# A change to a kernel

A Trainium2 kernel in Tile. Each change is traced through the code before it is run; then its result is given, and at the end why.

## The inputs

From the reference program:

~~~python
D_MODEL = 1024
BATCH = 1
SEQ = 128
DEPTH = 2
DEC_BATCH = 1
DEC_SEQ = 512
PAST_LEN = 256
GRID_W = 64
HEAD_DIM = 64
A_HEADS = 8
A_KV_HEADS = 2
A_REP = A_HEADS // A_KV_HEADS
A_WIDTH = A_HEADS * HEAD_DIM
A_KV_WIDTH = A_KV_HEADS * HEAD_DIM
Q_BLOCK = 128
ROPE_THETA = 10000.0
B_HEADS = 4
B_DK = 32
B_DV = 64
B_QK_WIDTH = B_HEADS * B_DK
B_WIDTH = B_HEADS * B_DV
GATE_RANK = 16
GATE_TAU = 16.0
C_HEADS = 4
C_DK = 64
C_DV = 64
C_QK_WIDTH = C_HEADS * C_DK
C_WIDTH = C_HEADS * C_DV
CONV_WIDTH = 5
CONV_CH = 2 * C_QK_WIDTH + C_WIDTH
CHUNK = 64
N_DIR = 2
MIX_WIDTH = A_WIDTH + B_WIDTH + C_WIDTH
D_FF = -(-(8 * D_MODEL) // (3 * 256)) * 256
PROJ_SIZES = (A_WIDTH, A_KV_WIDTH, A_KV_WIDTH,
              B_QK_WIDTH, B_QK_WIDTH, B_WIDTH, B_WIDTH, N_DIR * GATE_RANK,
              C_QK_WIDTH, C_QK_WIDTH, C_WIDTH, C_WIDTH, N_DIR * C_HEADS, N_DIR * C_HEADS)
PROJ_WIDTH = sum(PROJ_SIZES)
EPS = 1e-6
kernel_name = 'hybrid_dit_gqa_gla_deltanet_step'
def setup_inputs(seed: int = 0) -> dict:
    key = jax.random.key(seed)
    ks = jax.random.split(key, 26)
    f32 = jnp.float32
    def nrm(k, shape, s):
        return jax.random.normal(k, shape, f32) * s
    dt = jnp.exp(jax.random.uniform(ks[18], (DEPTH, N_DIR, C_HEADS), f32,
                                    math.log(1e-3), math.log(1e-1)))
    return {
        'x_prompt': nrm(ks[0], (BATCH, SEQ, D_MODEL), 1.0),
        'x_sample': nrm(ks[1], (DEC_BATCH, DEC_SEQ, D_MODEL), 1.0),
        'cache_k': nrm(ks[3], (DEC_BATCH, DEPTH, PAST_LEN, A_KV_HEADS, HEAD_DIM), 1.0),
        'cache_v': nrm(ks[4], (DEC_BATCH, DEPTH, PAST_LEN, A_KV_HEADS, HEAD_DIM), 1.0),
        'state_gla': nrm(ks[5], (DEC_BATCH, DEPTH, N_DIR, B_HEADS, B_DK, B_DV), 0.3),
        'state_delta': nrm(ks[6], (DEC_BATCH, DEPTH, N_DIR, C_HEADS, C_DK, C_DV), 0.3),
        'c': nrm(ks[2], (DEC_BATCH, D_MODEL), 1.0),
        'c_ctx': nrm(ks[7], (D_MODEL,), 1.0),
        'w_mod': nrm(ks[8], (DEPTH, D_MODEL, 6 * D_MODEL), D_MODEL ** -0.5),
        'b_mod': nrm(ks[9], (DEPTH, 6 * D_MODEL), 0.02),
        'norm_gains': 1.0 + nrm(ks[10], (DEPTH, 4, D_MODEL), 0.05),
        'w_in': nrm(ks[11], (DEPTH, D_MODEL, PROJ_WIDTH), D_MODEL ** -0.5),
        'qk_gain': 1.0 + nrm(ks[12], (DEPTH, 2, HEAD_DIM), 0.05),
        'w_gla_gate': nrm(ks[13], (DEPTH, N_DIR, GATE_RANK, B_QK_WIDTH), GATE_RANK ** -0.5),
        'b_gla_gate': nrm(ks[14], (DEPTH, N_DIR, B_QK_WIDTH), 0.1),
        'gla_norm': 1.0 + nrm(ks[15], (DEPTH, B_DV), 0.05),
        'conv_w': nrm(ks[16], (DEPTH, CONV_WIDTH, CONV_CH), CONV_WIDTH ** -0.5),
        'a_log': jnp.log(jax.random.uniform(ks[17], (DEPTH, N_DIR, C_HEADS), f32, 1.0, 16.0)),
        'dt_bias': dt + jnp.log(-jnp.expm1(-dt)),
        'delta_norm': 1.0 + nrm(ks[19], (DEPTH, C_DV), 0.05),
        'w_out': nrm(ks[20], (DEPTH, MIX_WIDTH, D_MODEL), MIX_WIDTH ** -0.5),
        'w_gate': nrm(ks[21], (DEPTH, D_MODEL, D_FF), D_MODEL ** -0.5),
        'w_up': nrm(ks[22], (DEPTH, D_MODEL, D_FF), D_MODEL ** -0.5),
        'w_down': nrm(ks[23], (DEPTH, D_FF, D_MODEL), D_FF ** -0.5),
    }
def setup_inputs(seed=0):
    import zlib
    import numpy as np
    out = dict(_drawn_inputs(seed))
    spreads = {}
    factors = {'state_gla': 8.0}
    for name, (base, spread) in spreads.items():
        noise = np.random.default_rng([zlib.crc32(name.encode()), seed]).standard_normal(out[name].shape)
        drawn = base * np.exp(spread * noise) if base else spread * noise
        out[name] = __import__('jax').numpy.asarray(drawn.astype(out[name].dtype))
    for name, factor in factors.items():
        out[name] = (out[name] * factor).astype(out[name].dtype)
    return out
~~~

## The kernel

This version passes the check below. Parts that the changes do not touch are left out, as marked.

~~~python
from contextlib import ExitStack
import numpy as np
import concourse.bass as bass
import concourse.tile as tile
from concourse import mybir
from concourse._compat import with_exitstack
F32 = mybir.dt.float32
F32R = mybir.dt.float32r
AF = mybir.ActivationFunctionType
ALU = mybir.AluOpType
AX = mybir.AxisListType
PSUM = bass.MemoryType.PSUM
D = 1024
DEPTH = 2
TCTX, TLAT = 128, 512
T = TCTX + TLAT
NT = T // 128
NCH = T // 64
KD = D // 128
HALF = T // 2
DFF = 2816
NFF = DFF // 128
PW = 2608
EPS = 1e-6
GRID_W = 64
OFF = dict(qa=0, ka=512, va=640, qb=768, kb=896, vb=1024, rb=1280, gcode=1536,
           qc=1568, kc=1824, vc=2080, gc=2336, bcac=2592)
C_ID, C_ONES, C_B64, C_TRI = 0, 128, 256, 384
C_TRIS, C_NEG, C_GM, C_ONE = 640, 768, 896, 960
C_SEL = 964
C_W = 966
# ... lines 32 to 67 left out
def _ap(base, off, dims):
    return bass.AP(base.tensor, base.offset + off, [list(base.ap[0])] + [list(x) for x in dims])
@with_exitstack
def tile_hybrid_dit(ctx: ExitStack, tc: tile.TileContext, I: dict, O: dict):
    nc = tc.nc
    PE, ACT, DVE, POOL, SP = nc.tensor, nc.scalar, nc.vector, nc.gpsimd, nc.sync
    cpool = ctx.enter_context(tc.tile_pool(name="cpool", bufs=1))
    npool = ctx.enter_context(tc.tile_pool(name="npool", bufs=2))
    gpool = ctx.enter_context(tc.tile_pool(name="gpool", bufs=1))
    def g20(i, dt, name):
        return gpool.tile([128, KD, T], dt, tag=f"g{i}", name=name)
# ... lines 79 to 81 left out
    def open_pool(key, name, side):
        st = ExitStack()
        pools[key] = (st, st.enter_context(tc.tile_pool(name=name, bufs=1, side=side, reuse_waits="tile")))
    def close_pool(key):
        pools.pop(key)[0].close()
    def P_(key):
        return pools[key][1]
    aspill = [nc.dram_tensor(f"aspill{l}", (6, 128, T), F32, kind="Internal").ap() for l in range(DEPTH)]
    gspill = [nc.dram_tensor(f"gspill{l}", (4, 128, T), F32, kind="Internal").ap() for l in range(DEPTH)]
    xspill = [nc.dram_tensor(f"xspill{l}", (128, KD, T), F32, kind="Internal").ap() for l in range(DEPTH)]
    psB = ctx.enter_context(tc.tile_pool(name="psB", bufs=2, space=PSUM))
    psS = ctx.enter_context(tc.tile_pool(name="psS", bufs=2, space=PSUM))
    def bigps(name="pb"):
        return psB.tile([128, 2, 512], F32, tag="B", name=name)
    def smallps(name="ps", ring="S"):
        return psS.tile([128, 512], F32, tag=ring, name=name)
    def cps(name):
        return smallps(name, "C")
    cst = cpool.tile([128, C_W], F32, name="cst")
# ... lines 101 to 111 left out
    def keep(i):
        if pinned:
            tc.keep_in_program_order(i)
        return i
    def mm(out, lhsT, rhs, start=True, stop=True):
        keep(PE.matmul(out, lhsT=lhsT, rhs=rhs, start=start, stop=stop))
    def pet(out, in_):
        n = in_.shape[0]
        keep(PE.transpose(out, in_, ident[:n, :n]))
    def tt(out, a, b, op, eng=None):
        (eng or DVE).tensor_tensor(out=out, in0=a, in1=b, op=op)
    def act(out, in_, f, **kw):
        i = keep(ACT.activation(out, in_, f, **kw))
        if f == AF.Silu:
            last_silu[0] = i.ins
        elif f == AF.Exp:
            last_exp[0] = i.ins
        return i
    last_silu, last_exp = [None], [None]
    def exp_ln_tables():
        with tc.issue_after(last_silu[0]):
            return ACT.preload_act_table_set("natural_log_exp_and_others").ins
    def split(hi, lo, src):
        act(hi, src, AF.Copy)
        tt(lo, src, hi.bitcast(F32), ALU.subtract)
    def bcl(ap, n):
        return ap.unsqueeze(len(ap.shape)).to_broadcast(list(ap.shape) + [n])
    def bc1(ap, n):
        return ap.unsqueeze(1).to_broadcast([ap.shape[0], n] + list(ap.shape[1:]))
    def load_cols(rows_list, n, name):
        r = P_("w0").tile([128, 128], F32, tag="rows", name=name + "_r", bufs=4)
        at = 0
        for src, k in rows_list:
            SP.dma_start(out=r[at:at + k, :], in_=src)
            at += k
        ps = smallps()
        pet(ps[:, :n], r[:n, :])
        c = cpool.tile([128, n], F32, name=name)
        DVE.tensor_copy(c, ps[:, :n])
        return c
    open_pool("x", "xp_in", "left")
    open_pool("w", "wp_mix0", "right")
    open_pool("w0", "wp_in", "right")
    WB = [2, 2]
    xT = P_("x").tile([128, KD, T], F32, tag="xT", name="xT")
    open_pool("io", "io_in", "left")
    for i in range(NT):
        xr = P_("io").tile([128, D], F32, tag="xrow", name="xr", bufs=5)
        SP.dma_start(out=xr, in_=I["x_prompt"][0] if i == 0 else I["x_sample"][0, (i - 1) * 128:i * 128, :])
        for g in range(2):
            ps = smallps()
            for k in range(4):
                pet(ps[:, k * 128:(k + 1) * 128], xr[:, (g * 4 + k) * 128:(g * 4 + k + 1) * 128])
            o = xT[:, g * 4:g * 4 + 4, i * 128:(i + 1) * 128]
            src = ps.rearrange("p (k t) -> p k t", t=128)
            if g == 0:
                DVE.tensor_copy(o, src)
            else:
                act(o, src, AF.Copy)
    close_pool("io")
    crow = P_("w0").tile([128, 128], F32, tag="rows", name="crow", bufs=4)
    SP.dma_start(out=crow[0:8, :], in_=I["c_ctx"].rearrange("(k p) -> k p", p=128))
    SP.dma_start(out=crow[8:16, :], in_=I["c"][0].rearrange("(k p) -> k p", p=128))
    csil = P_("w0").tile([128, 128], F32, tag="rows", name="csil", bufs=4)
    act(csil[:16, :], crow[:16, :], AF.Silu)
    ps = smallps()
    pet(ps[:, :16], csil[:16, :])
    cond = cpool.tile([128, KD, 32], F32, name="cond")
    DVE.memset(cond, 0.0)
    DVE.tensor_copy(cond[:, :, 0:2], ps[:, :16].rearrange("p (c k) -> p k c", c=2))
    gains = load_cols([(I["norm_gains"].rearrange("l i (k p) -> (l i k) p", p=128), 64)], 64, "gains")
    bmod = load_cols([(I["b_mod"].rearrange("l (j p) -> (l j) p", p=128), 96)], 96, "bmod")
    modc = [cpool.tile([128, 48, 2], F32, name=f"modc{l}") for l in range(DEPTH)]
    MQ = SP
    regions = []
    def mod_steps(l, nb, ring="S", early=False):
        ps = smallps("pmod", ring)
        wp = P_("w0" if early else "w")
        kn, bufs = (4, 14) if early else (2, 2)
        for kh in range(KD // kn):
            if regions:
                raw = regions[0].rearrange("p (k n) -> p k n", k=kn)
                regions.append(regions.pop(0))
            else:
                raw = wp.tile([128, kn, 256], F32, tag="mraw", name="mraw", bufs=bufs)
            (SP if early else MQ).dma_start(out=raw, in_=I["w_mod"][l, kh * kn * 128:(kh + 1) * kn * 128, nb * 256:(nb + 1) * 256]
                         .rearrange("(k p) n -> p k n", p=128))
            for i in range(kn):
                k = kh * kn + i
                j = k % 4
                mm(ps[32 * j:32 * j + 32, :256], cond[:, k, :], raw[:, i, :], start=(k < 4), stop=(k >= 4))
            if not early:
                yield
        rows = wp.tile([128, 256], F32, tag="mrows", name="mrows", bufs=2 if early else 1)
        act(rows, ps[:, :256], AF.Copy)
        yield
        ps2 = (bigps("pmodt")[:, 0, :4] if early else ps[:, 256:260]).rearrange("p (j r) -> p j r", r=2)
        for j in range(2):
            mm(ps2[:, j, :], rows[:, j * 128:(j + 1) * 128], sel)
        tt(modc[l][:, nb * 2:nb * 2 + 2, :], ps2, bcl(bmod[:, l * 48 + nb * 2:l * 48 + nb * 2 + 2], 2), ALU.add)
    def mod_gemv(chunks, hold, z):
        accs = [z[:, 1024 * i:1024 * i + 1024].rearrange("p (s n) -> p s n", s=2) for i in range(2)]
        raws = [z[:, 2048 + 512 * i:2560 + 512 * i] for i in range(6)]
        for l, c in chunks:
            acc = accs[0]
            accs.append(accs.pop(0))
            for k in range(KD):
                raw = raws[0]
                raws.append(raws.pop(0))
                SP.dma_start(out=raw, in_=I["w_mod"][l, k * 128:(k + 1) * 128, c * 512:(c + 1) * 512])
                for s in range(2):
                    if k == 0:
                        DVE.tensor_scalar(out=acc[:, s, :], in0=raw, scalar1=cond[:, k, s:s + 1], scalar2=None,
                                          op0=ALU.mult)
                    else:
                        DVE.scalar_tensor_tensor(out=acc[:, s, :], in0=raw, scalar=cond[:, k, s:s + 1],
                                                 in1=acc[:, s, :], op0=ALU.mult, op1=ALU.add)
                if k % 4 < hold:
                    yield
                yield
            ps = smallps("pmod", "C")
            for j in range(4):
                for s in range(2):
                    mm(ps[:, 2 * j + s:2 * j + s + 1], acc[:, s, j * 128:(j + 1) * 128], ones[:, 0:1])
            tt(modc[l][:, c * 4:c * 4 + 4, :], ps[:, :8].rearrange("p (j s) -> p j s", s=2),
               bcl(bmod[:, l * 48 + c * 4:l * 48 + c * 4 + 4], 2), ALU.add)
            yield
    def pair2(ap, p, b):
        return ap[:, 2 * p:2 * p + 2, halves[b]]
    class SumSq:
        def __init__(self):
            self.acc = npool.tile([128, HALF], F32, tag="acc", name="acc")
            self.n = 0
        def add(self, src):
            sq = npool.tile([128, 2, HALF], F32, tag="sq", name="sq", bufs=3)
            act(sq, src, AF.Square)
            self.n += 1
            if self.n == 1:
                tt(self.acc, sq[:, 0, :], sq[:, 1, :], ALU.add)
            elif self.n < 4:
                for i in range(2):
                    tt(self.acc, self.acc, sq[:, i, :], ALU.add)
            else:
                self.last = sq
        def rstd(self):
            ps = smallps("prs")
            for i, a in enumerate((self.acc, self.last[:, 0, :], self.last[:, 1, :])):
                mm(ps[:, :HALF], ones, a, start=(i == 0), stop=(i == 2))
            r = npool.tile([128, HALF], F32, tag="hr", name="rstd", bufs=2)
            act(r, ps[:, :HALF], AF.Ln, scale=1.0 / D, bias=epsc)
            act(r, r, AF.Exp, scale=-0.5)
            return r
    def gain_cols(l, gi, j, plus, ks=slice(0, KD), a=None):
        if a is None:
            a = npool.tile([128, KD, 2], F32, tag=f"acol{int(plus)}", name="acol")
        ak = a[:, ks, :]
        g = bcl(gains[:, (l * 4 + gi) * 8 + ks.start:(l * 4 + gi) * 8 + ks.stop], 2)
        tt(ak, modc[l][:, j * 8 + ks.start:j * 8 + ks.stop, :], g, ALU.mult)
        if plus:
            tt(ak, ak, g, ALU.add)
        return a
    def pre_norm_pair(l, b, x, r, a, shift_j, hh, hl, p, u):
        for i in range(2):
            k = 2 * p + i
            for t0, t1, s in segs[b]:
                c = slice(t0 - b * HALF, t1 - b * HALF)
                t = slice(t0, t1)
                sh = modc[l][:, shift_j * 8 + k, s:s + 1]
                DVE.scalar_tensor_tensor(out=u[:, i, c], in0=x[:, k, t], scalar=a[:, k, s:s + 1],
                                         in1=r[:, c], op0=ALU.mult, op1=ALU.mult)
                act(hh[:, k, t], u[:, i, c], AF.Identity, bias=sh)
                DVE.scalar_tensor_tensor(out=hl[:, k, t], in0=u[:, i, c], scalar=sh,
                                         in1=hh[:, k, t].bitcast(F32), op0=ALU.add, op1=ALU.subtract)
    def pre_norm(l, b, x, acc, a, shift_j, hh, hl, y):
        r = acc.rstd()
        for p in range(KD // 2):
            pre_norm_pair(l, b, x, r, a, shift_j, hh, hl, p, pair2(y, p, b))
    def post_norm(b, x, y, acc, a, nacc):
        r = acc.rstd()
        for p in range(KD // 2):
            u = pair2(y, p, b)
            tt(u, u, bc1(r, 2), ALU.mult)
            for i in range(2):
                k = 2 * p + i
                for t0, t1, s in segs[b]:
                    xs = x[:, k, t0:t1]
                    DVE.scalar_tensor_tensor(out=xs, in0=u[:, i, t0 - b * HALF:t1 - b * HALF], scalar=a[:, k, s:s + 1],
                                             in1=xs, op0=ALU.mult, op1=ALU.add)
            if nacc is not None:
                nacc.add(pair2(x, p, b))
    started = []
    def hot():
        return tc.high_priority() if started else ExitStack()
    def wsplit(raw, K, n, home=None):
        with hot():
            hi, lo = home or [P_("w").tile([128, 8, 128], F32R, tag=t, name=t, bufs=WB[1]) for t in ("whi", "wlo")]
            act(hi[:, :K, :n], raw[:, :K, :n], AF.Copy)
            tt(lo[:, :K, :n], raw[:, :K, :n], hi[:, :K, :n].bitcast(F32), ALU.subtract)
        return hi, lo
    def wload(src, K, name="wraw", home=None):
        with hot():
            raw = P_("w").tile([128, 8, 128], F32, tag="wraw", name=name, bufs=WB[0])
            SP.dma_start(out=raw[:, :K, :], in_=src.rearrange("(k p) n -> p k n", p=128))
        return wsplit(raw, K, 128, home)
    def spare_homes():
        z = g20(1, F32R, "wspare").rearrange("p k t -> p (k t)")
        z = [z[:, 1024 * i:1024 * i + 1024].rearrange("p (k n) -> p k n", n=128) for i in range(4)]
        return [(z[0], z[1]), (z[2], z[3])]
    later = []
    def tick():
        if later and next(later[0], later) is later:
            later.pop()
    def product(w, xh, xl, K, M=128):
        hi, lo = w
        ps = bigps("pmm")
        for W, xs in ((hi, (xh, xl)), (lo, (xh,))):
            for k in range(K):
                if k % (K // 2) == 0:
                    tick()
                for X in xs:
                    for b in range(2):
                        mm(ps[:M, b, :HALF], W[:, k, :M], X[:, k, b * HALF:(b + 1) * HALF],
                           start=(k == 0 and W is hi and X is xh),
                           stop=(k == K - 1 and W is lo))
        return ps
    def product_half(ws, xh, xl, K, b):
        ps = bigps("pmm")
        for i, (hi, lo) in enumerate(ws):
            for W, xs in ((hi, (xh, xl)), (lo, (xh,))):
                for k in range(K):
                    if k == 0:
                        tick()
                    for X in xs:
                        mm(ps[:, i, :HALF], W[:, k, :], X[:, k, halves[b]], start=(k == 0 and W is hi and X is xh),
                           stop=(k == K - 1 and W is lo))
        return ps
    def half2(ap):
        return ap.rearrange("p (b t) -> p b t", b=2)
    def head_rstd(src, inv, name, ring="S"):
        sq = npool.tile([128, T], F32, tag="sq", name="hsq", bufs=3)
        act(sq, src, AF.Square)
        for hs in halves:
            ps = smallps("phn", ring)
            mm(ps[:, :HALF], bones, sq[:, hs])
            r = npool.tile([128, HALF], F32, tag="hr", name=name, bufs=2)
            act(r, ps[:, :HALF], AF.Ln, scale=inv, bias=epsc)
            act(r, r, AF.Exp, scale=-0.5)
            yield hs, r
    xacc = [SumSq() for _ in range(2)]
    for b in range(2):
        for p in range(KD // 2):
            xacc[b].add(pair2(xT, p, b))
    hh, hl = g20(0, F32R, "hh"), g20(1, F32R, "hl")
    steps = [mod_steps(0, nb, "SC"[i % 2], True) for i, nb in enumerate((0, 4, 1, 5, 2, 6, 3, 7))]
    next(steps[0])
    pinned.append(True)
    with tc.issue_after(exp_ln_tables()):
        r0 = [xacc[b].rstd() for b in range(2)]
        a1 = None
        for at in range(8):
            if at < 7:
                next(steps[at + 1])
            next(steps[at], None)
            if at % 2:
                p = at // 2
                a1 = gain_cols(0, 0, 1, True, slice(2 * p, 2 * p + 2), a1)
                u = npool.tile([128, 2, HALF], F32, tag="sq", name="u", bufs=3)
                pre_norm_pair(0, 0, xT, r0[0], a1, 0, hh, hl, p, u)
        pinned.clear()
        for p in range(KD // 2):
            u = npool.tile([128, 2, HALF], F32, tag="sq", name="u", bufs=3)
            pre_norm_pair(0, 1, xT, r0[1], a1, 0, hh, hl, p, u)
    pre_w = [wload(I["w_in"][0, :, OFF["qc"] + 128 * t:OFF["qc"] + 128 * t + 128], KD) for t in (4, 5)]
    convw = load_cols([(I["conv_w"].rearrange("l w (t p) -> (l w t) p", p=128), 60)], 60, "convw")
    hr = P_("w0").tile([128, 128], F32, tag="rows", name="hr", bufs=4)
    for half in range(2):
        cs = slice(half * 64, half * 64 + 64)
        SP.dma_start(out=hr[0:4, cs], in_=I["qk_gain"].rearrange("l i e -> (l i) e"))
        SP.dma_start(out=hr[4:6, cs], in_=I["gla_norm"])
        SP.dma_start(out=hr[6:8, cs], in_=I["delta_norm"])
    hps = smallps()
    pet(hps[:, :8], hr[:8, :])
    hgain = cpool.tile([128, 8], F32, name="hgain")
    DVE.tensor_copy(hgain, hps[:, :8])
    qgain = cpool.tile([128, 2], F32, name="qgain")
    DVE.tensor_scalar(out=qgain, in0=hgain[:, 0:4:2], scalar1=0.125, scalar2=None, op0=ALU.mult)
    alog = cpool.tile([128, 16], F32, name="alog")
    SP.dma_start(out=alog, in_=I["a_log"].rearrange("l d h -> (l d h)").partition_broadcast(128))
    dtb = cpool.tile([128, 2, 8], F32, name="dtb")
    SP.dma_start(out=dtb.rearrange("p l x -> p (l x)"),
                 in_=I["dt_bias"].rearrange("l d h -> (l d h)").partition_broadcast(128))
    nea = cpool.tile([128, 2, 8], F32, name="nea")
    act(nea.rearrange("p l x -> p (l x)"), alog, AF.Exp)
    DVE.tensor_scalar(out=nea, in0=nea, scalar1=-1.0, scalar2=None, op0=ALU.mult)
    wgg = []
    for l in range(DEPTH):
        w = cpool.tile([64, 256], F32, name=f"wgg{l}")
        POOL.memset(w, 0.0)
        for d in range(2):
            SP.dma_start(out=w[16 * d:16 * d + 16, 128 * d:128 * d + 128], in_=I["w_gla_gate"][l, d])
        SP.dma_start(out=w[48:49, :], in_=I["b_gla_gate"][l].rearrange("d k -> (d k)").unsqueeze(0))
        wgg.append(w)
    for l in range(DEPTH):
        SP.dma_start(out=xspill[l], in_=xT)
        if l:
            close_pool("f")
        close_pool("x")
        if l:
            close_pool("m")
        if l:
            close_pool("w")
            open_pool("w", f"wp_mix{l}", "right")
        else:
            close_pool("w0")
        WB[:] = [2, 2]
        open_pool("mix", f"mix{l}", "left")
        mp = P_("mix")
        def p5(tag, name):
            return mp.tile([128, 1280], F32, tag=tag, name=name)
        def t2(name, dt=F32):
            return mp.tile([128, T], dt, tag="t2", name=name, bufs=4)
        def small(shape, tag, bufs=2):
            return mp.tile(shape, F32, tag=tag, name=tag, bufs=bufs)
        for _ in range(3):
            t2("place")
        for tag, n in (("vtb", 1280), ("qb", T), ("kb", T), ("gsm", T), ("kq", 2560), ("vtc", 1280), ("ktc", 1280),
                       ("att0", 1280), ("att1", 1280), ("TPT0", 1280), ("TPT1", 1280)):
            mp.tile([128, n], F32, tag=tag, name="place")
        open_pool("inv", f"inv{l}", "left")
        def t5(name):
            return P_("inv").tile([128, 1280], F32, tag="t5", name=name, bufs=6)
        if l == 0:
            for d in ("TPT0","TPT1"):
                z = p5(d, "mraws")
                regions += [z[:, 0:512], z[:, 512:1024]]
            later.append(m for nb in range(8, 20) for m in mod_steps(0, nb))
        def proj(col):
            return product(wload(I["w_in"][l, :, col:col + 128], KD), hh, hl, KD)
        def to_token(dst, src, j, ring="S"):
            for i0, n in ((0, 4), (4, 1)):
                pt = smallps("ptok", ring)
                for i in range(n):
                    pet(pt[:, i * 128:(i + 1) * 128], src[:, (i0 + i) * 128:(i0 + i + 1) * 128])
                act(dst[:, i0:i0 + n, j * 128:(j + 1) * 128],
                    pt[:, :n * 128].rearrange("p (i e) -> p i e", e=128), AF.Copy)
        def to_units(dst, src, j):
            for i0, n in ((0, 4), (4, 1)):
                pt = cps("ptok")
                for i in range(n):
                    pet(pt[:, i * 128:(i + 1) * 128], src[:, (i0 + i) * 128:(i0 + i + 1) * 128])
                pv = pt[:, :n * 128].rearrange("p (i e) -> p i e", e=128)
                for p in range(2):
                    for x in range(2):
                        o = dst[64 * x:64 * x + 64, 2 * i0 + p:2 * (i0 + n):2, j, :]
                        v = pv[64 * p:64 * p + 64, :, 64 * x:64 * x + 64]
                        if p == x:
                            act(o, v, AF.Copy)
                        else:
                            DVE.tensor_copy(o, v)
        kq = mp.tile([128, 2560], F32, tag="kq", name="kq").rearrange("p (j c t) -> p j c t", j=2, c=2)
        vtc = p5("vtc", "vtc").rearrange("p (c j e) -> p c j e", c=NCH, j=2)
        def conv(t, cb):
            y = t5("cy")
            for w in range(5):
                wc = convw[:, l * 30 + w * 6 + t:l * 30 + w * 6 + t + 1]
                if w == 0:
                    DVE.tensor_scalar(out=y[:, :642], in0=cb[:, 0:642], scalar1=wc, scalar2=None, op0=ALU.mult)
                else:
                    DVE.scalar_tensor_tensor(out=y[:, :642], in0=cb[:, w:w + 642], scalar=wc, in1=y[:, :642],
                                             op0=ALU.mult, op1=ALU.add)
            dst = kq[:, t % 2, 1 if t < 2 else 0, :] if t < 4 else t2("vfc")
            act(dst[:, 0:128], y[:, 0:128], AF.Silu)
            act(dst[:, 128:640], y[:, 130:642], AF.Silu)
            if t >= 4:
                to_units(vtc, dst, t - 4)
        for ts in ((4, 5), (2, 3), (0, 1)):
            ws, cbs = [], []
            for t in ts:
                ws.append(pre_w.pop(0) if pre_w else wload(I["w_in"][l, :, OFF["qc"] + 128 * t:OFF["qc"] + 128 * t + 128], KD))
                cb = t5("cb")
                POOL.memset(cb[:, 0:2], 0.0)
                POOL.memset(cb[:, 130:132], 0.0)
                POOL.memset(cb[:, 644:648], 0.0)
                cbs.append(cb)
            started.append(True)
            for b in range(2):
                ps = product_half(ws, hh, hl, KD, b)
                for i, cb in enumerate(cbs):
                    if b == 0:
                        act(cb[:, 2:130], ps[:, i, 0:128], AF.Copy)
                        act(cb[:, 132:324], ps[:, i, 128:320], AF.Copy)
                    else:
                        act(cb[:, 324:644], ps[:, i, 0:320], AF.Copy)
            for t, cb in zip(ts, cbs):
                conv(t, cb)
# ... lines 507 to 511 left out
        with tc.high_priority():
            raw = P_("w").tile([128, 8, 128], F32, tag="wraw", name="wsm", bufs=WB[0])
# ... lines 514 to 519 left out
        gsm = mp.tile([128, T], F32, tag="gsm", name="gsm")
# ... lines 521 to 554 left out
        E = [P_("inv").tile([128, 1280], F32, tag=f"E{d}", name="E").rearrange("p (u t) -> p u t", u=20)
# ... lines 556 to 571 left out
        for c, t in ((0, 0), (0, 1), (1, 0), (1, 1)):
            v = kq[:, t, c, :]
            for hs, r in head_rstd(v, 1.0, "lrstd", "C"):
# ... lines 575 to 577 left out
                else:
                    tt(v[:, hs], v[:, hs], r, ALU.mult)
        ktc = p5("ktc", "ktc").rearrange("p (c j e) -> p c j e", c=NCH, j=2)
        for j in range(2):
            to_units(ktc, kq[:, j, 0, :], j)
        attc = [p5(f"att{d}", "attc").rearrange("p (u t) -> p u t", u=20) for d in range(2)]
        for c0 in range(0, NCH, 2):
            ps = cps("pkk")
# ... lines 586 to 595 left out
        A = E
# ... lines 597 to 603 left out
        for d in range(2):
# ... lines 605 to 616 left out
            DVE.tensor_copy(_ap(x, 0, [[33, 32]]), bT[:, d, :])
            Mx.append(m)
            X.append(x)
        for jj in range(31):
            n, m = 31 - jj, jj + 1
            tvs = []
            for d in range(2):
                j = jj if d == 0 else 31 - jj
                r0, c0 = (j + 1, 0) if d == 0 else (0, j)
                tv = P_("inv").tile([128, 256], F32, tag=f"fs{d}", name="fs")[:, :n * m].rearrange("p (a b) -> p a b", a=n)
                tt(tv, _ap(Mx[d], r0 * 32 + j, [[32, n], [0, m]]), _ap(X[d], j * 32 + c0, [[0, n], [1, m]]), ALU.mult)
                tvs.append((_ap(X[d], r0 * 32 + c0, [[32, n], [1, m]]), tv))
            for xblk, tv in tvs:
                tt(xblk, xblk, tv, ALU.subtract)
        TPT = []
        for d in range(2):
            f, g = d, 1 - d
            TD = t5("TD")[:, :1024].rearrange("p (u t) -> p u t", u=32)
# ... lines 635 to 640 left out
            Y = t5("Y")[:, :T].rearrange("p (u s) -> p u s", u=20)
            tp = p5(f"TPT{d}", "TPT").rearrange("p (u t) -> p u t", u=20)
            POOL.memset(tp, 0.0)
            for u0, n in ((0, 16), (16, 4)):
                py = cps("py")
# ... lines 646 to 654 left out
            for u0, n in ((0, 16), (16, 4)):
# ... lines 656 to 659 left out
                for rf in rfs:
                    act(tp[rf, u0:u0 + n, 32 * g:32 * g + 32], py[rf, :n * 32].rearrange("p (u s) -> p u s", s=32),
                        AF.Copy, scale=-1.0)
            TPT.append(tp)
        close_pool("inv")
        def rope(x):
            xl = x[:, TCTX:T]
            rot = npool.tile([128, T], F32, tag="sq", name="rot", bufs=3)[:, :512]
            DVE.stream_shuffle(out=rot, in_=xl, mask=[(i + 16) % 32 for i in range(32)])
            tt(rot, rot, sin, ALU.mult)
            tt(xl, xl, cos, ALU.mult)
            tt(xl, xl, rot, ALU.add)
        def norm_rope(x, col, name):
            for hs, r in head_rstd(x, 1.0 / 64.0, name):
                DVE.scalar_tensor_tensor(out=x[:, hs], in0=x[:, hs], scalar=col, in1=r, op0=ALU.mult, op1=ALU.mult)
            rope(x)
        ropet = mp.tile([128, 1024], F32, tag="rope", name="rope")
# ... lines 677 to 683 left out
        qb = mp.tile([128, T], F32, tag="qb", name="qb")
        ps = proj(OFF["qb"])
        act(half2(qb), ps[:, :, :HALF], AF.Copy, scale=32.0 ** -0.5)
        kb = mp.tile([128, T], F32, tag="kb", name="kb")
        ps = proj(OFF["kb"])
        act(half2(kb), ps[:, :, :HALF], AF.Copy)
        vtb = p5("vtb", "vtb").rearrange("p (i e) -> p i e", i=NT)
        for j in range(2):
            vb = t2("vb")
# ... lines 693 to 695 left out
        for j in (5, 1, 2, 3):
# ... lines 697 to 699 left out
            SP.dma_start(out=aspill[l][j], in_=z)
        while later:
            tick()
        regions.clear()
        close_pool("w")
        m32 = g20(0, F32, "m32")
# ... lines 706 to 709 left out
        def btile(n, tag):
            return bp.tile([128, n], F32, tag=tag, name=tag)
        gl, SB, dg = btile(1280, "gl"), btile(1280, "SB"), btile(T, "dgB")
        qId = [btile(T, f"qI{d}") for d in range(2)]
        def gate_half(g0, b):
            g = npool.tile([128, 2, HALF], F32, tag="sq", name="gate", bufs=3)
            for j in range(2):
                SP.dma_start(out=g[:, j, :], in_=gspill[l][g0 + j][:, halves[b]])
            return g
        def gated_out(k0, gain, gate, b, ring):
            o = m32[:, k0:k0 + 2, halves[b]]
            sq = npool.tile([128, 2, HALF], F32, tag="sq", name="osq", bufs=3)
            act(sq, o, AF.Square)
            for j in range(2):
                ps = smallps("phn", ring)
                mm(ps[:, :HALF], bones, sq[:, j, :])
                r = npool.tile([128, HALF], F32, tag="hr", name="orstd", bufs=2)
# ... lines 727 to 731 left out
        def group_a():
# ... lines 733 to 735 left out
            vA = ap.tile([128, T], F32, tag="PT", name="vA", bufs=2)
            SP.dma_start(out=vA, in_=aspill[l][5])
            V = ap.tile([128, 7, 128], F32, tag="V", name="V")
# ... lines 739 to 742 left out
            ko = ap.tile([128, 128], F32, tag="nr", name="ko", bufs=2)
# ... lines 744 to 751 left out
            KH, KL = [], []
            def keys(g):
                a = kv[:, g * 896:(1 + g) * 896].bitcast(F32R)
                b = kv[:, (2 + g) * 896:(3 + g) * 896].bitcast(F32R)
                own, oth = slice(64 * g, 64 * g + 64), slice(64 * (1 - g), 64 * (1 - g) + 64)
                for src, cs in ((kA, slice(0, T)), (kct, slice(T, 896))):
                    act(a[own, cs], src[own, :], AF.Copy)
                    act(a[oth, cs], src[own, :], AF.Copy)
                    for o in (own, oth):
                        tt(b[o, cs], src[own, :], a[own, cs].bitcast(F32), ALU.subtract)
                KH.append(a)
                KL.append(b)
            keys(0)
            yield
            for j in range(4):
# ... lines 767 to 773 left out
                qs = ap.tile([128, 2, T], F32R, tag="qs", name="qs", bufs=2)
# ... lines 775 to 781 left out
                for qt in range(NT):
                    nk, wb, nb = (1, 128, 1) if qt == 0 else (6, 384, 2)
                    kt0 = 0 if qt == 0 else 128
                    rs = ap.tile([128, 2], F32, tag="rs", name="rs", bufs=2)
                    PT, pS = [], []
                    for x in range(2):
                        ps = bigps("pS")
                        pS.append(ps)
                        for b in range(nb):
                            ksl = slice(kt0 + b * wb, kt0 + (b + 1) * wb)
                            ql = qs[:, x, qt * 128:(qt + 1) * 128]
                            mm(ps[:, b, :wb], ql, KH[g][:, ksl], start=True, stop=False)
                            mm(ps[:, b, :wb], ql, KL[g][:, ksl], start=False, stop=True)
                        nm = ap.tile([128, 1], F32, tag="nm", name="nm", bufs=2)
                        DVE.tensor_reduce(out=nm, in_=ps[:, :nb, :wb], axis=AX.XY, op=ALU.max, negate=True)
                        Pm = ap.tile([128, 768], F32, tag="Pm", name="Pm", bufs=2)
                        act(Pm[:, :nk * 128].rearrange("p (b t) -> p b t", b=nb), ps[:, :nb, :wb], AF.Exp,
                            bias=nm, accum_out=rs[:, x:x + 1])
                        pT = ap.tile([128, 6, 128], F32, tag="PT", name="PT", bufs=2)
                        for b in range(nb):
                            n = min(3, nk)
                            for k in range(n):
                                pet(ps[:, b, k * 128:(k + 1) * 128], Pm[:, (3 * b + k) * 128:(3 * b + k + 1) * 128])
                            o = pT[:, 3 * b:3 * b + n, :].rearrange("p k t -> p (k t)")
                            act(o, ps[:, b, :n * 128], AF.Copy)
                        PT.append(pT)
                    po, pn = pS[0][:, 0, 384:512], pS[1][:, 0, 384:512]
                    for k in range(nk):
# ... lines 810 to 812 left out
                    ri = ap.tile([128, 2], F32, tag="ri", name="ri", bufs=2)
# ... lines 814 to 816 left out
                    nr = ap.tile([128, 128], F32, tag="nr", name="nr", bufs=2)
# ... lines 818 to 820 left out
        def decays():
            for d in range(2):
                e = bp.tile([128, 1280], F32, tag=f"eg{d}", name="eg").rearrange("p (j t) -> p j t", j=2)
                for j in range(2):
                    for i0, n in ((0, 4), (4, 1)):
# ... lines 826 to 831 left out
                        act(e[:, j, i0 * 128:(i0 + n) * 128], ps[:, :n * 128], AF.Exp)
                eg.append(e)
        def group_c():
            oC = m32[:, 6:8, :]
            S = {}
            seqs = {}
            for d in range(2):
                for s in range(2):
# ... lines 840 to 846 left out
                    S[d, s] = st
                    c = [0, 1] if s == 0 else list(range(2, 10))
                    seqs[d, s] = c if d == 0 else c[::-1]
            seen = set()
# ... lines 851 to 903 left out
        def group_b():
            def b2(name):
                return bp.tile([128, T], F32, tag="b2", name=name, bufs=6)
# ... lines 907 to 921 left out
            SB = SB.rearrange("p (d c v) -> p d c v", d=2, c=NCH)
            qb3, kb3 = (z.rearrange("p (c t) -> p c t", t=64) for z in (qb, kb))
            bcum = []
            for d in range(2):
                b = b2("bcum")
                for i0, n in ((0, 4), (4, 1)):
# ... lines 928 to 930 left out
                    act(b[:, i0 * 128:(i0 + n) * 128], ps[:, :n * 128], AF.Copy, scale=1.0 / 16.0)
                bcum.append(b)
            yield
            att = bp.tile([128, 1280], F32, tag="gl", name="attB").rearrange("p (i h t) -> p i h t", i=NT, h=4)
            for d in range(2):
# ... lines 936 to 948 left out
                tt(q, q, qb, ALU.mult)
                qI.append(q)
                orders = ([0, 1], list(range(2, 10))) if d == 0 else ([1, 0], list(range(9, 1, -1)))
                POOL.memset(SB[:, d, orders[0][0], :], 0.0)
                SP.dma_start(out=SB[:, d, orders[1][0], :], in_=I["state_gla"][0, l, d].rearrange("h k v -> (h k) v"))
                pu = [smallps("pu") for _ in range(2)]
                for seq in orders:
                    for c in (seq if seq is orders[0] else seq[:-1]):
                        P = slice(64 * (c % 2), 64 * (c % 2) + 64)
# ... lines 958 to 1017 left out
            for i0, n in ((0, 4), (4, 1)):
# ... lines 1019 to 1030 left out
                for p in range(2):
                    pi = smallps("poi")
                    P = slice(64 * p, 64 * p + 64)
# ... lines 1034 to 1049 left out
        A, B, C = group_a(), group_b(), group_c()
# ... lines 1051 to 1063 left out
        close_pool("mix")
        close_pool("a")
        open_pool("x", f"xp{l}", "left")
        xT = P_("x").tile([128, KD, T], F32, tag="xT", name="xT")
        open_pool("f", f"ffn{l}", "left")
        open_pool("w", f"wp_ffn{l}", "right")
        open_pool("m", f"yp{l}", "right")
        fp = P_("f")
        def fsplit(name):
            return [fp.tile([128, KD, T], F32R, tag=t, name=name + t) for t in ("fh", "fl")]
        WB[:] = [2, 6]
        mhh, mhl = fsplit("m")
        for b, t in enumerate(halves):
            with tc.high_priority() if b else ExitStack():
                if b:
                    gated_out(4, 4, gate, 1, "S")
                    order.close()
                for k in (6, 7, 0, 1, 2, 3, 4, 5):
                    split(mhh[:, k, t], mhl[:, k, t], m32[:, k, t])
        def run_units(units, ahead, load, step, between=None):
            first, last = ahead
            n = len(units)
            seq = []
            for g in ([units[:first]] if first else []) + [[u] for u in units[first:n - last]] + \
                    ([units[n - last:]] if last else []):
                late = g[-1:] + g[:-1] if last and g[-1] == units[-1] else g
                seq += [(u, 0) for u in g] + [(u, 1) for u in late]
            W = {}
            for at, (u, b) in enumerate(seq):
                if between is not None and at == len(seq) - last:
                    between()
                if u not in W:
                    W[u] = load(u)
                step(u, b, W[u])
        y = P_("m").tile([128, KD, T], F32, tag="y", name="y")
        acc = [SumSq() for _ in range(2)]
        def w_out_load(p):
            if p == 2:
                SP.dma_start(out=xT, in_=xspill[l])
            return [wload(I["w_out"][l, :, n * 128:(n + 1) * 128], KD, home=spare[n % 2] if p == 3 else None)
                    for n in (2 * p, 2 * p + 1)]
        def w_out_step(p, b, ws):
            ps = product_half(ws, mhh, mhl, KD, b)
            with hot():
                act(pair2(y, p, b), ps[:, :, :HALF], AF.Copy)
                acc[b].add(pair2(y, p, b))
        spare = spare_homes()
        hh, hl = g20(0, F32R, "hh"), g20(1, F32R, "hl")
        a0, a1 = gain_cols(l, 1, 2, False), gain_cols(l, 2, 4, True)
        def turn(b):
            xacc = SumSq()
            post_norm(b, xT, y, acc[b], a0, xacc)
            pre_norm(l, b, xT, xacc, a1, 3, hh, hl, y)
        run_units(list(range(4)), (0, 4), w_out_load, w_out_step, lambda: turn(0))
        turn(1)
        last_norm = last_exp[0]
        if l + 1 < DEPTH:
            SP.dma_start(out=xspill[l + 1], in_=xT)
            z = P_("x").tile([128, KD, T], F32, tag="xT", name="mgemv").rearrange("p k t -> p (k t)")
            later.append(mod_gemv([(l, 10), (l, 11)] + [(l + 1, c) for c in range(12)], 2, z))
        y = P_("m").tile([128, KD, T], F32, tag="y", name="yf")
        for f0, f1 in ((0, 6), (6, 14), (14, 22)):
            fh, fl = fsplit("f")
            if f1 == NFF:
                acc = [SumSq() for _ in range(2)]
            def up_load(j):
                return [wload(I[w][l, :, j * 128:(j + 1) * 128], KD) for w in ("w_gate", "w_up")]
            def up_step(j, b, ws):
                ps = product_half(ws, hh, hl, KD, b)
                sg_ = fp.tile([128, HALF], F32, tag="sg", name="sg", bufs=2)
                with tc.issue_after(last_norm):
                    act(sg_, ps[:, 0, :HALF], AF.Silu)
                tt(sg_, ps[:, 1, :HALF], sg_, ALU.mult)
                split(fh[:, j - f0, halves[b]], fl[:, j - f0, halves[b]], sg_)
            def down_load(p):
                return [wload(I["w_down"][l, f0 * 128:f1 * 128, n * 128:(n + 1) * 128], f1 - f0,
                              home=spare[n % 2] if f1 == NFF and p == 3 else None) for n in (2 * p, 2 * p + 1)]
            def down_step(p, b, ws):
                ps = product_half(ws, fh, fl, f1 - f0, b)
                if f0 == 0:
                    act(pair2(y, p, b), ps[:, :, :HALF], AF.Copy)
                elif f1 < NFF:
                    tt(pair2(y, p, b), ps[:, :, :HALF], pair2(y, p, b), ALU.add)
                else:
                    with hot():
                        tt(pair2(y, p, b), ps[:, :, :HALF], pair2(y, p, b), ALU.add)
                        acc[b].add(pair2(y, p, b))
            run_units(list(range(f0, f1)), (3 if f0 == 0 else 0, 0), up_load, up_step)
            if f1 < NFF:
                run_units(list(range(4)), (0, 0), down_load, down_step)
        if l + 1 < DEPTH:
            while later:
                tick()
            xT = P_("x").tile([128, KD, T], F32, tag="xT", name="xT")
            SP.dma_start(out=xT, in_=xspill[l + 1])
            a1 = gain_cols(l + 1, 0, 1, True)
        a0 = gain_cols(l, 3, 5, False)
        spare = spare_homes()
        if l + 1 < DEPTH:
            hh, hl = g20(0, F32R, "hh"), g20(1, F32R, "hl")
        tables = ExitStack()
        def turn(b):
            if b == 0:
                tables.enter_context(tc.issue_after(exp_ln_tables()))
            xacc = SumSq() if l + 1 < DEPTH else None
            post_norm(b, xT, y, acc[b], a0, xacc)
            if l + 1 < DEPTH:
                pre_norm(l + 1, b, xT, xacc, a1, 0, hh, hl, y)
        run_units(list(range(4)), (0, 4), down_load, down_step, lambda: turn(0))
        turn(1)
        tables.close()
    close_pool("f")
    close_pool("m")
    close_pool("w")
    open_pool("io", "io_out", "left")
    for i in range(NT):
        xr = P_("io").tile([128, D], F32, tag="xrow", name="yr", bufs=3)
        for g in range(2):
            ps = smallps()
# ... lines 1183 to 1191 left out
_INS = ["x_prompt", "x_sample", "cache_k", "cache_v", "state_gla", "state_delta", "c", "c_ctx", "w_mod", "b_mod",
        "norm_gains", "w_in", "qk_gain", "w_gla_gate", "b_gla_gate", "gla_norm", "conv_w", "a_log", "dt_bias",
        "delta_norm", "w_out", "w_gate", "w_up", "w_down"]
_OUTS = [("y_prompt", (1, TCTX, D)), ("y_sample", (1, TLAT, D)),
         ("new_cache_k", (1, DEPTH, TCTX, 2, 64)), ("new_cache_v", (1, DEPTH, TCTX, 2, 64)),
         ("new_state_gla", (1, DEPTH, 2, 4, 32, 64)), ("new_state_delta", (1, DEPTH, 2, 4, 64, 64))]
def kernel(**inputs):
# ... lines 1199 to 1204 left out
    for name, a in named.items():
        arrays[f"in_{name}_dram"] = a
        I[name] = nc.dram_tensor(f"in_{name}_dram", a.shape, mybir.dt.from_np(a.dtype), kind="ExternalInput").ap()
    for name, shape in _OUTS:
        O[name] = nc.dram_tensor(f"out_{name}_dram", shape, F32, kind="ExternalOutput").ap()
# ... lines 1210 to 1214 left out
~~~

## The check

Each version is built for the chip and then run in the instruction-level simulator with its race detector on. The run must end, and the outputs must be finite and agree with the reference within bounds. A version can fail by a data race, a semaphore race, a deadlock, NaN or inf, wrong values, a read of memory that it has not written, or a refusal by the build. The simulator fills memory that was never written with NaN and refuses most reads of bytes that still belong to an earlier tile. Tile gives a tile its slot at its first write; tiles of one tag take their slots in the order in which the code first writes them, while other ready work may be reordered; a deadlock over slots is found when the kernel is built.

## Change 1, to the kernel above

~~~diff
--- before.py
+++ after.py
@@ -209,9 +209,8 @@
         for j in range(2):
             mm(ps2[:, j, :], rows[:, j * 128:(j + 1) * 128], sel)
         tt(modc[l][:, nb * 2:nb * 2 + 2, :], ps2, bcl(bmod[:, l * 48 + nb * 2:l * 48 + nb * 2 + 2], 2), ALU.add)
-    def mod_gemv(chunks, hold, z):
-        accs = [z[:, 1024 * i:1024 * i + 1024].rearrange("p (s n) -> p s n", s=2) for i in range(2)]
-        raws = [z[:, 2048 + 512 * i:2560 + 512 * i] for i in range(6)]
+    def mod_gemv(chunks, hold, accs, raws):
+        accs = [a.rearrange("p (s n) -> p s n", s=2) for a in accs]
         for l, c in chunks:
             acc = accs[0]
             accs.append(accs.pop(0))
@@ -441,10 +440,12 @@
         def t5(name):
             return P_("inv").tile([128, 1280], F32, tag="t5", name=name, bufs=6)
         if l == 0:
-            for d in ("TPT0","TPT1"):
+            for d in ("att0", "att1"):
                 z = p5(d, "mraws")
                 regions += [z[:, 0:512], z[:, 512:1024]]
-            later.append(m for nb in range(8, 20) for m in mod_steps(0, nb))
+            later.append(mod_gemv([(0, c) for c in (4, 5, 6, 7)], 1,
+                                  [p5(d, "maccs")[:, 0:1024] for d in ("TPT0", "TPT1")], list(regions)))
+            later.append(m for nb in range(16, 20) for m in mod_steps(0, nb))
         def proj(col):
             return product(wload(I["w_in"][l, :, col:col + 128], KD), hh, hl, KD)
         def to_token(dst, src, j, ring="S"):
@@ -1120,7 +1121,9 @@
         if l + 1 < DEPTH:
             SP.dma_start(out=xspill[l + 1], in_=xT)
             z = P_("x").tile([128, KD, T], F32, tag="xT", name="mgemv").rearrange("p k t -> p (k t)")
-            later.append(mod_gemv([(l, 10), (l, 11)] + [(l + 1, c) for c in range(12)], 2, z))
+            later.append(mod_gemv([(l, 10), (l, 11)] + [(l + 1, c) for c in range(12)], 2,
+                                  [z[:, 1024 * i:1024 * i + 1024] for i in range(2)],
+                                  [z[:, 2048 + 512 * i:2560 + 512 * i] for i in range(6)]))
         y = P_("m").tile([128, KD, T], F32, tag="y", name="yf")
         for f0, f1 in ((0, 6), (6, 14), (14, 22)):
             fh, fl = fsplit("f")
~~~

### Trace

1. The diff, hunk by hunk.
 - `mod_gemv(chunks, hold, accs, raws)`: the buffers become arguments. `accs` entries are viewed as `[128, 2, 512]`; `raws` is rotated as passed.
 - Layer 0 set-up: `regions` now comes from tags `att0`, `att1` (bufs 1, 1280 fp32 each) instead of `TPT0`, `TPT1`. A `mod_gemv` over chunks 4..7 with hold 1 is appended to `later`, with accumulators on `TPT0/1`. A second entry, `mod_steps` for nb 16..19, is appended after it.
 - FFN call: the same slices of `z` are passed explicitly.

2. FFN call. Accumulators are `z[:, 0:1024]` and `z[:, 1024:2048]`; raws are six pieces from 2048 to 5120, and KD*T = 5120. These are the old slices. This hunk changes nothing.

3. Operands of the new gemv. Each accumulator slice is 1024 fp32 of a 1280 tile and splits into 2 x 512. Each raw is 512 wide, matching the DMA from `w_mod[l, k*128:(k+1)*128, c*512:(c+1)*512]`. At k = 0 `tensor_scalar` writes `acc[:, s, :]` without reading it; k = 1..7 then read it back. Both SBUF tensor inputs start at partition 0, so the different-quadrant hang in the Trainium skill's VectorE page does not arise. The eight one-column matmuls per chunk land in columns 0..7 of one bank and each is a complete group with start and stop set. Nothing later accumulates into them, so clearing the bank's bits is harmless. `ones` has 128 columns and column 0 is used. Legal.

4. Space. The tags `att0/1` and `TPT0/1` were already laid out by the "place" loop at 1280 each. The gemv adds no tag, and `mod_steps` takes its raws from `regions`, with `mrows` as before. No growth.

5. Which columns of `modc[0]` are meant to be written, 48 in all?
 - Early steps nb 0..7 write columns 0..15.
 - Gemv chunks c = 4..7 write `c*4:c*4+4`, columns 16..31.
 - `mod_steps` nb 16..19 write `nb*2:nb*2+2`, columns 32..39.
 - FFN chunks 10, 11 write columns 40..47.
 The plan covers all 48, provided each generator in `later` runs to its end.

6. Does `tick` run both generators? The lines are:
 `if later and next(later[0], later) is later:` / `later.pop()`.
 It advances the entry at index 0, while `pop()` without an argument removes the last entry. In the version before, only one entry was present at a time, so first and last were the same. Now `later = [gemv, steps]`.

7. Run it. Per chunk the gemv yields once for each of 8 k values and once more where `k % 4 < 1` (k = 0 and 4), giving 10, plus one after the `modc` add: 11. Four chunks give 44 yields.
 - Tick 1: gemv reaches its first yield after the two DVE ops for k = 0; the list stays at length 2.
 - Tick 22: the second chunk's closing yield; length 2.
 - Tick 44: the yield after chunk 7's add into columns 28..31; length 2.
 - Tick 45: gemv is exhausted, `next` returns the default `later`, and `later.pop()` removes `steps`, which has never been advanced. The list is `[gemv]`, exhausted.
 - Tick 46: the default is returned again and gemv is popped. The list is empty.
 The four `mod_steps` generators for nb 16..19 are lazy; their bodies never start. `while later: tick()` does not help, since it uses the same `tick` and stops at the empty list.

8. Does anything else write `modc[0][:, 32:40]`? `modc` tiles come from `cpool.tile([128, 48, 2], ...)` with no memset. In the printed lines the only writers are `mod_steps` and `mod_gemv`; the FFN gemv for layer 0 covers only chunks 10 and 11. Columns 32..39 stay unwritten.

9. Who reads them? In layer 0, before the FFN: `a0, a1 = gain_cols(l, 1, 2, False), gain_cols(l, 2, 4, True)`. The second call has j = 4 and executes `tt(ak, modc[l][:, j * 8 + ks.start:j * 8 + ks.stop, :], g, ALU.mult)`, that is columns 32..39. This reads memory never written. The result feeds `pre_norm` in `turn(0)` and then every FFN product of layer 0. Columns 16..23 (j = 2) and 24..31 (j = 3) are written by the gemv and are sound.

10. Can the moved regions deadlock first, at the build? `attc` is a later tile of tags `att0/1`, so its first write waits for the release of `mraws`, hence for the gemv's last read. The gemv's `pmod` uses ring C, as does `pkk`, just after the `attc` line. If a gemv chunk were still open in the code after `pkk`, its C tile could wait behind a `pkk` tile whose reader waits for the `att` slot. Ticks before `attc`: three conv groups x 2 halves x 4 = 24 are printed. Each full `product` call adds 4, and 45 are needed to exhaust the gemv. The remaining calls are in lines left out (507 to 571). The columns not projected elsewhere in print are the small gates, two each of `rb` and `gc`, and two of the six `aspill` tiles: about seven products, 28 ticks, 52 in all if they stand there. That would suffice, but the placement cannot be confirmed, so the cycle remains a possibility only.

11. The accumulators on `TPT0/1` are last used by tick 44, and `tp` is first written much later, after the substitution loop. Once `steps` has been dropped, no read of `regions` remains after the gemv. This narrows the slot hazard to the gemv alone.

12. Weighing. The dropped generator follows from `later.pop()` on a two-entry list and holds on every schedule: columns 32..39 of `modc[0]` are read by `gain_cols(0, 2, 4, True)` with no writer. The slot cycle through `att0/1` would come earlier, at the build, but depends on unseen calls and is less likely on the count. The forecast is a read of never-written memory, which would appear as NaN if it were let through.

Verdict before the run: it reads memory that it has not written, or goes out of bounds (chance of passing: 3 in 100).

### Result

The version read memory that it had not written, or went out of bounds.

~~~text
RuntimeError: Attempt to read data for sbuf tensor modc0_178 (id: 20) accessed memory that's uninitialized
~~~

## Trying a fix

Steps 6 to 9 found this fault. The message's `modc0_178` is `modc[0]`: `later.pop()` drops the unstarted `mod_steps` entry, so columns 32 to 39 have no writer when `gain_cols(l, 2, 4, True)` reads them. The exhausted entry at index 0 must be removed instead.

~~~diff
--- before.py
+++ after.py
@@ -320,5 +320,5 @@
     def tick():
         if later and next(later[0], later) is later:
-            later.pop()
+            later.pop(0)
     def product(w, xh, xl, K, M=128):
         hi, lo = w
~~~

`pop(0)` removes the finished gemv at tick 45; steps 16 to 19 then write columns 32 to 39. The revived steps read `regions` until tick 64, likely past the write of `attc`, whose slot then waits for them. Their `pmod` tiles use ring S, while the printed `attc` chain uses ring C, so a cycle is not evident. A slot deadlock through left-out lines is the remaining risk. Chance of passing: 77 in 100.

The patched version passed the check.

The run confirms that the one-line patch ends the refused read and that no slot cycle or race was found with the revived reads of `regions`; the patched version was not run on a chip. It cures the fault and gives up nothing of the change. That those reads pass the write of `attc` was a guess at left-out lines. `tick` is the only printed place that removes an entry from `later`.

## Why change 1 failed

The rule comes from Python list semantics in the code: `pop()` without an argument takes the last entry, while `tick` advances the first. The version before the change held the same `later.pop()`, but only one entry was ever in its list, where first and last are the same. A chip would be harmed: nothing in the printed code fills those columns, so the layer 0 FFN scale would be leftover bytes (not run).

The trace in hindsight. Steps 6 and 7 decided it: the entry advanced and the entry popped differ once two are queued. Steps 8 and 9 name the tile and its reader, and they hold. Step 10 rested on left-out lines for about seven `product` calls and a total of 52 ticks. The first result bears on its doubt: the build got through to a simulated read, so no slot cycle over `att0`/`att1` was found in that version. The patched version passed with the same tags and the extra reads of `regions`, so none was found there either.

To carry over. When a change queues a second generator in a list that has held only one, check that the entry advanced is the entry removed on exhaustion, and list which output columns each generator alone writes.
